# A change to a kernel

A Trainium2 kernel in Tile. Each change is traced through the code before it is run; then its result is given, and at the end why.

## The inputs

From the reference program:

~~~python
D_MODEL = 1024
BATCH = 1
SEQ = 256
DEPTH = 1
HEAD_DIM = 64
N_BRANCH = 4
BRANCH_WIDTH = D_MODEL // 2
SWA_HEADS = BRANCH_WIDTH // HEAD_DIM
SWA_KV_HEADS = SWA_HEADS // 4
SWA_WINDOW = 128
SWA_BLOCK = 128
CONV_CH = BRANCH_WIDTH
CONV_WIDTH = 31
FOX_HEADS = BRANCH_WIDTH // HEAD_DIM
FOX_QBLOCK = 128
FOX_FGATE_BIAS = 3.0
MOBA_HEADS = BRANCH_WIDTH // HEAD_DIM
MOBA_BLOCK = 256
MOBA_TOPK = 3
MOBA_QCHUNK = 128
D_FF = 2816
FFN_CONV_WIDTH = 3
REL_BUCKETS = 32
REL_MAX_DIST = 128
N_BIAS_HEADS = SWA_HEADS + MOBA_HEADS
EPS = 1e-6
NEG = -1e30
IN_SIZES = (
    SWA_HEADS * HEAD_DIM, SWA_KV_HEADS * HEAD_DIM, SWA_KV_HEADS * HEAD_DIM,
    2 * CONV_CH,
    FOX_HEADS * HEAD_DIM, FOX_HEADS * HEAD_DIM, FOX_HEADS * HEAD_DIM, FOX_HEADS,
    MOBA_HEADS * HEAD_DIM, MOBA_HEADS * HEAD_DIM, MOBA_HEADS * HEAD_DIM,
    N_BRANCH * D_MODEL,
)
D_IN = sum(IN_SIZES)
IN_SPLITS = tuple(int(s) for s in np.cumsum(IN_SIZES)[:-1])
CHUNK = 64
Q_BLOCK = 128
X_HEADS = 4
def setup_inputs(seed=0):
    out = dict(first_inputs(seed))
    for name, value in second_inputs(seed + 1).items():
        if name != "x":
            out[name + "_2"] = value
    return out
def setup_inputs(seed=0):
    import zlib
    import numpy as np
    out = dict(_drawn_inputs(seed))
    spreads = {}
    factors = {'sinks': 3.907,
     'lambda_k2_2': 3.256,
     'xattn_norm_g_2': 5.12,
     'mem_norm_g_2': 5.295,
     'b_gu_2': 47.185,
     'b_down_2': 54.216,
     'final_norm_g_2': 7.928,
     'ffn_norm_g_2': 6.332,
     'b_router_2': 8.0}
    for name, (base, spread) in spreads.items():
        noise = np.random.default_rng([zlib.crc32(name.encode()), seed]).standard_normal(out[name].shape)
        drawn = base * np.exp(spread * noise) if base else spread * noise
        out[name] = __import__('jax').numpy.asarray(drawn.astype(out[name].dtype))
    for name, factor in factors.items():
        out[name] = (out[name] * factor).astype(out[name].dtype)
    return out
~~~

## The kernel

This version passes the check below. Parts that the changes do not touch are left out, as marked.

~~~python
import math
from contextlib import ExitStack, contextmanager
import numpy as np
import concourse.bass as bass
import concourse.tile as tile
from concourse import mybir
from concourse._compat import with_exitstack
from concourse.masks import make_identity
F32 = mybir.dt.float32
F32R = mybir.dt.float32r
BF16 = mybir.dt.bfloat16
I32 = mybir.dt.int32
# ... lines 13 to 16 left out
PSUM = bass.MemoryType.PSUM
NEG = -1e30
P = 128
T = 256
D = 1024
DFF = 2816
NFC = DFF // P
NE = 32
TOPK = 4
CAP = 64
NRAW = 6
FIRST = "xnolmkpppgfhppdeijpcbaA"
LATER = "x no lm p p fg p p de hi jk p p bc Aa".split()
# ... lines 30 to 36 left out
def kernel_body(ctx: ExitStack, tc: tile.TileContext, A, out, probe=None, stop=None):
    nc = tc.nc
    V, S, G, PE = nc.vector, nc.scalar, nc.gpsimd, nc.tensor
    ld = nc.sync.dma_start
    ldc = nc.sync.dma_start
    def stopped(n):
        return stop is not None and stop == n
# ... lines 44 to 50 left out
    def behind(m):
        with ExitStack() as es:
            for ins in m.values():
                es.enter_context(tc.issue_after(ins.ins))
            yield
# ... lines 56 to 59 left out
    splitp = bs_.enter_context(tc.tile_pool(name="split", reuse_waits="tile", bufs=3))
# ... lines 61 to 71 left out
    def ps(name, tag="mm"):
        return pst["pool"].tile([P, 512], F32, tag=tag, name=name, bufs=pst["tags"][tag])
    psum_phase("b1", mm=3, sc=2, tr=2, y=1)
# ... lines 75 to 80 left out
    G.affine_select(out=cmask[:, P:], in_=cmask[:, P:], pattern=[[-1, P]], compare_op=ALU.is_ge,
                    fill=NEG, base=0, channel_multiplier=1)
# ... lines 83 to 85 left out
    G.affine_select(out=tri[:, :P], in_=tri[:, :P], pattern=[[1, P]], compare_op=ALU.is_ge,
                    fill=0.0, base=0, channel_multiplier=-1)
# ... lines 88 to 140 left out
    def kview(w, cols):
        return w[:, cols].rearrange("(k p) c -> p k c", p=P)
    def split(src, shape, eng=None):
# ... lines 144 to 160 left out
    def hilo(hi, lo, src, scale=None):
        if scale is None:
            S.copy(hi, src)
            r = V.tensor_sub(lo, src, hi.bitcast(F32))
        else:
            S.activation(hi, src, AF.Copy if isinstance(scale, float) else AF.Identity, scale=scale)
            r = V.scalar_tensor_tensor(lo, src, scale, hi.bitcast(F32), op0=ALU.mult, op1=ALU.subtract)
        return r
    def f_units(w, col0, n, nk=8):
        for c in range(0, n, 2):
            m = min(2, n - c)
            t = raw_tile([P, nk, m * P], lambda t: [(t, kview(w, slice(col0 + c * P, col0 + (c + m) * P)))])
            for i in range(m):
                yield split(t[:, :, i * P:(i + 1) * P], [P, nk, P])
    def t_units(w, col0, n, nk=8):
        for k in range(0, nk, 4):
# ... lines 177 to 179 left out
            for i in range(0, kk, 2):
                ii = min(2, kk - i)
                yield k + i, ii, split(t[:, i:i + ii, :], [P, ii, n])
    def dense_steps(act, w, col0, n, nk, evac, tag="mm"):
        po = [ps(f"dt{rawc[0]}_{b}", tag) for b in range(2)]
# ... lines 185 to 205 left out
    def sq(ss, junk, src, h, b, eng=None):
        if eng is V:
            V.scalar_tensor_tensor(junk, src, 1.0 / D, src, op0=ALU.mult, op1=ALU.mult, accum_out=ss[:, h, b:b + 1])
        else:
            S.activation(junk, src, AF.Square, scale=1.0 / 32, accum_out=ss[:, h, b:b + 1])
    def half(h):
        return slice(h * 512, (h + 1) * 512)
# ... lines 213 to 218 left out
    def scaled(xs, src, r):
        for h in range(2):
            for b in range(2):
                V.tensor_scalar(xs[:, b, half(h)], src[:, b, half(h)], r[:, b:b + 1], None, op0=ALU.mult)
    def f_pair(pool, name, tags=("ahi", "alo"), bufs=1):
        return tuple(pool.tile([P, 8, T], F32R, tag=t, name=f"{name}_{q}", bufs=bufs) for t, q in zip(tags, "hl"))
    def every(n, c):
        f = n * P * (c // n) + c % n
        return slice(f, f + n * P - n + 1, n)
    def turn(src, c2, name, pstag, diag=None, n=1):
        pt = ps(f"{name}_t{c2}", pstag)
        for i in range(2):
            for b in range(2):
                o, x = pt[:, i * T + b * P:i * T + (b + 1) * P], src[:, b, every(n, 2 * c2 + i)]
                if diag is None:
# ... lines 234 to 237 left out
    def to_f(dst, src, g, name, part=(0, 1, 2, 3), pstag="tr", diag=None):
        for c2 in part:
            pt = turn(src, c2, name, pstag, diag)
            for i in range(2):
                c = 2 * c2 + i
                r = hilo(dst[0][:, c, :], dst[1][:, c, :], pt[:, i * T:(i + 1) * T], scale=g[:, c:c + 1])
        return r
    b1 = b0
    p1 = b1.enter_context(tc.tile_pool(name="b1", reuse_waits="tile", bufs=1))
    w_in = A["w_in"][0]
    xs = pn.tile([P, 2, D], F32, tag="xs", name="h1_xs", bufs=1)
    ss = sums("h1")
    for b in range(2):
        for h in range(2):
            sq(ss, xs[:, b, half(h)], x_t[:, b, half(h)], h, b, V if h else S)
    r = rstd2(ss, 1e-6, small_r("h1"))
    dg = xs[:, :, :P]
    for b in range(2):
        V.tensor_scalar(dg[:, b, :], ident, r[:, b:b + 1], None, op0=ALU.mult)
    hact = f_pair(pn, "h1")
    h1_last = {"V": to_f(hact, x_t, vec["ln1"], "h1", diag=dg)}
    NJ = 384
    scr = nc.dram_tensor("bias_scr", (16, P, NJ), F32, kind="Internal").ap()
    scr1 = nc.dram_tensor("bias_row", (16, NJ), F32, kind="Internal").ap()
    def rel_bias():
        frev = p1.tile([16, NJ], F32, tag="xln", name="frev")
        starts = bucket_starts()
        for b in range(32):
            j0, j1 = T - starts[b + 1], T - starts[b]
            G.tensor_copy(frev[:, j0:j1], rbt[:, b:b + 1].to_broadcast([16, j1 - j0]))
        G.memset(frev[:, T:], NEG)
        G.memset(frev[0:8, 0:P], NEG)
        return frev
    def scr_steps():
        with behind({"R": last["R"]}):
            ld(scr1, frev)
        yield
        with behind({"R": last["R"]}):
            ld(scr, scr1.unsqueeze(1).to_broadcast([16, P, NJ]))
        yield
    def toeplitz(name, h0):
        t = pn.tile([P, 8, T], F32, tag="t8", name=name, bufs=2)
        with behind({"R": last["R"]}):
            ld(t, bass.AP(tensor=scr.tensor, offset=h0 * P * NJ + P - 1,
                          ap=[[NJ - 1, P], [P * NJ, 8], [1, T]]))
        return t
    frev = scr_step = None
    hconv = p1.tile([P, 4, 30 + T], F32, name="hconv")
    G.memset(hconv[:, :, 0:30], 0.0)
    def taps(c, on_v):
        def first():
            (V if on_v else G).tensor_scalar(convo[:, c, :], hconv[:, c, 0:T], vec["conv_w"][:, c:c + 1],
                                             vec["conv_b"][:, c:c + 1], op0=ALU.mult, op1=ALU.add)
        yield first
        for k in range(1, 31):
            def tap(k=k):
                w = vec["conv_w"][:, k * 4 + c:k * 4 + c + 1]
                if on_v:
                    V.scalar_tensor_tensor(convo[:, c, :], hconv[:, c, k:k + T], w, convo[:, c, :],
                                           op0=ALU.mult, op1=ALU.add)
                else:
                    if not prod:
                        prod.append(p1.tile([P, T + 272], F32, tag="xln", name="prod"))
                    G.tensor_scalar(prod[0][:, :T], hconv[:, c, k:k + T], w, 0.0, op0=ALU.mult, op1=ALU.add)
                    G.tensor_add(convo[:, c, :], convo[:, c, :], prod[0][:, :T])
            yield tap
    convo = p1.tile([P, 4, T], F32, tag="convo", name="convo")
    prod = []
    on_v = [(c, f) for c in (3,) for f in taps(c, True)]
    on_g = [(c, f) for c in (0,1,2) for f in taps(c, False)]
    ready = [-1]
    def fill(n):
        for i in range(n):
            for q in (on_g, on_v) if i % 3 == 2 else (on_g,):
                if q and q[0][0] <= ready[0]:
                    q.pop(0)[1]()
    def ub_chunks():
        nonlocal frev, scr_step
        for c in range(0, 4, 1):
            t = raw_tile([P, 8, 2, P], lambda t: [
                (t[:, :, 0, :], kview(w_in, slice(768 + c * P, 768 + (c + 1) * P))),
                (t[:, :, 1, :], kview(w_in, slice(1280 + c * P, 1280 + (c + 1) * P)))])
            ua = split(t[:, :, 0, :], [P, 8, P], None if c else G)
            pa = ps(f"ub_a{c}")
            mm3_f(pa[:, :T], ua, hact, 8)
            ug = split(t[:, :, 1, :], [P, 8, P], None if c else G)
            if c == 0:
                with behind({"lo": last["lo"]}):
                    frev = rel_bias()
                scr_step = scr_steps()
            pg = ps(f"ub_g{c}")
            mm3_f(pg[:, :T], ug, hact, 8)
            th = small.tile([P, T], F32, tag="th", name=f"ubth{c}")
            S.activation(th, pg[:, :T], AF.Tanh, scale=0.5)
            V.scalar_tensor_tensor(hconv[:, c, 30:], th, 1.0, pa[:, :T], op0=ALU.add, op1=ALU.mult)
            if c == 1:
                finish_vecs(v1, small)
                V.tensor_scalar(vec["conv_w"], vec["conv_w"], 0.5, None, op0=ALU.mult)
            if c >= 1:
                ready[0] = c
                fill(8)
    ub_chunks()
    NA, NV = 136, 1160
    vt = p1.tile([P, 2, NV - NA], F32, tag="memt", name="vt")
    vaf = prod[0][:, T:T + 2 * NA].rearrange("p (b c) -> p b c", b=2)
    VA, FC, VC, VD = 0, 128, 136, 648
    def vcols(b, c, w):
        return vaf[:, b, c:c + w] if c < NA else vt[:, b, c - NA:c - NA + w]
    tcols = [(0, 128, 640), (128, 8, 3328), (136, 512, 2816), (648, 512, 4360)]
    for g0, g1 in ((0, 388), (388, 774), (774, 1160)):
        n = g1 - g0
        po = [ps(f"tg{g0}_{b}") for b in range(2)]
        for k0 in range(0, 8, 4):
            def pieces(t):
                r = []
                for d0, w, s0 in tcols:
                    a, b = max(d0, g0), min(d0 + w, g1)
                    if a < b:
                        src = w_in[k0 * P:(k0 + 4) * P, s0 + a - d0:s0 + b - d0]
                        r.append((t[:, :, a - g0:b - g0], src.rearrange("(k p) c -> p k c", p=P)))
                return r
            t = raw_tile([P, 4, n], pieces)
            if (g0, k0) == (388, 0):
                next(scr_step)
            if (g0, k0) == (0, 0):
                next(scr_step)
            for i in range(0, 4, 2):
                u = split(t[:, i:i + 2, :], [P, 2, n])
                for ii in range(2):
                    k = k0 + i + ii
                    for b in range(2):
                        mm3_t(po[b][:, :n], (hact[0][:, :, b * P:(b + 1) * P], hact[1][:, :, b * P:(b + 1) * P]),
                              k, u, ii, k == 0, k == 7)
                fill(3)
        for b in range(2):
            for a, z in ((g0, min(NA, g1)), (max(g0, NA), g1)):
                if a < z:
                    S.copy(vcols(b, a, z - a), po[b][:, a - g0:z - g0])
    def qk_group(name, col0, n, scale_n):
        t = pn.tile([P, n, T], F32, tag="k8", name=name, bufs=2)
        for c, u in enumerate(f_units(w_in, col0, n)):
            po = ps(f"{name}{c}")
            mm3_f(po[:, :T], u, hact, 8)
            S.activation(t[:, c, :], po[:, :T], AF.Copy, scale=0.125 if c < scale_n else 1.0)
            fill(4)
        return t
    def swa_qk():
        t = pn.tile([P, 5, T], F32, tag="k8", name="swaqk", bufs=2)
        tr = [raw_tile([P, 8, 2, P], lambda t_: [
            (t_[:, :, 0, :], kview(w_in, slice(h * P, (h + 1) * P))),
            (t_[:, :, 1, :], kview(w_in, slice((h + 2) * P, (h + 3) * P)))]) for h in range(2)]
        for c in range(4):
            h, o = divmod(c, 2)
            u = split(tr[h][:, :, :, o * 64:(o + 1) * 64], [P, 8, 2, 64])
            u = (u[0].rearrange("p k a b -> p k (a b)"), u[1].rearrange("p k a b -> p k (a b)"))
            po = ps(f"swaq{c}")
            mm3_f(po[:, :T], u, hact, 8)
            S.activation(t[:, c, :], po[:, :T], AF.Copy, scale=0.125)
            fill(4)
        for u in f_units(w_in, 512, 1):
            po = ps("swak")
            mm3_f(po[:, :T], u, hact, 8)
            S.copy(t[:, 4, :], po[:, :T])
            fill(4)
        return t
    def attention(name, qk, kchunk, vcol, bias, sink=None, extra=None, cq=None):
        yh = p1.tile([P, 4, T], F32R, tag="yh", name=f"{name}_yh", bufs=3)
        yl = p1.tile([P, 4, T], F32R, tag="yl", name=f"{name}_yl", bufs=3)
        for p in range(4):
            nm = small.tile([P, 4], F32, tag="nm", name=f"{name}nm{p}", bufs=3)
            den = small.tile([P, 4], F32, tag="den", name=f"{name}den{p}", bufs=3)
            pt_ = {}
            for b in (1, 0):
                n = (b + 1) * P
                sc = [ps(f"{name}s{p}{b}{j}", "sc") for j in range(2)]
                for j in range(2):
                    PE.matmul(sc[j][:, :n], qk[j * 64:(j + 1) * 64, p, b * P:(b + 1) * P],
                              qk[j * 64:(j + 1) * 64, kchunk(p), 0:n], start=True, stop=extra is None)
                for j in range(2):
                    if extra is not None:
                        extra(sc[j], p, j, b)
                    i = 2 * j + b
                    nl = small.tile([P, T], F32, tag="nl", name=f"{name}nl{p}{b}{j}", bufs=2)
                    V.tensor_tensor_reduce(out=nl[:, :n], in0=sc[j][:, :n], in1=bias(p, j)[:, T - n:],
                                           scale=-1.0, scalar=sink[0](p, j) if sink else 3.0e38,
                                           op0=ALU.add, op1=ALU.min, accum_out=nm[:, i:i + 1])
                    eb = nm[:, i:i + 1]
                    if cq is not None:
                        cc = small.tile([P, 2], F32, tag="cc", name=f"{name}cc{p}{b}{j}", bufs=4)
                        V.tensor_sub(cc[:, 0:1], cq(p, j, b), eb)
                        V.tensor_sub(cc[:, 1:2], cq(p, j, b), cc[:, 0:1])
                        eb = cc[:, 1:2]
                    pm = small.tile([P, T], F32, tag="pm", name=f"{name}pm{p}{b}{j}", bufs=5)
                    S.activation(pm[:, :n], nl[:, :n], AF.Exp, bias=eb, scale=-1.0,
                                 accum_out=den[:, i:i + 1])
                    pt_[j, b] = pm
            if sink is not None:
# ... lines 435 to 456 left out
            hilo(yh[:, p, :], yl[:, p, :], py[:, :T])
        return yh, yl
# ... lines 459 to 484 left out
    V.tensor_scalar(ab, ab, 1.0, None, op0=ALU.add)
    S.activation(lg, ab, AF.Ln)
    V.tensor_scalar(y0, y0, 0.0, None, op0=ALU.min)
# ... lines 488 to 499 left out
    for q in range(3):
        rows_ = slice(32 * q, 32 * q + 8)
        G.tensor_copy(pick[rows_, :], ident[rows_, rows_])
        for b in range(2):
            G.tensor_copy(nlr[:, b, rows_], nlf[:, b * 8:(b + 1) * 8])
# ... lines 505 to 510 left out
        V.tensor_sub(crest[:72], crp[:72, :T], crow[:72])
        V.tensor_copy(crow[32:40], crest[32:40])
        V.tensor_copy(crow[64:72], crest[64:72])
        V.tensor_sub(crest[64:72], crest[64:72], crow[64:72])
        V.tensor_copy(crow[64:72], crest[64:72])
    def fox_extra(sc, p, j, b):
        h = 2 * p + j
        n = (b + 1) * P
        PE.matmul(sc[:, :n], pick[:72, h:h + 1].to_broadcast([72, P]), crow[:72, :n], start=False, stop=True)
    yc = attention("fox", qc, lambda p: 4 + p, lambda p, j: VC + 64 * (2 * p + j),
                   lambda p, j: cmask, extra=fox_extra,
                   cq=lambda p, j, b: cqt[:, b * 8 + 2 * p + j:b * 8 + 2 * p + j + 1])
    qd = qk_group("mobaqk", 3336, 8, 4)
    toep_d = toeplitz("toep_d", 8)
    yd = attention("moba", qd, lambda p: 4 + p, lambda p, j: VD + 64 * (2 * p + j),
                   lambda p, j: toep_d[:, 2 * p + j, :])
    merged = pn.tile([P, 8, T], F32, tag="xs", name="merged", bufs=1)
    def gate_proj(n, y, first):
        gu = f_units(w_in, 4872 + n * D, 8)
        wb = A["w_br"][0, n]
        for d2 in range(4):
            cols = slice(d2 * T, (d2 + 1) * T)
            for i in range(2):
                d = 2 * d2 + i
                u = next(gu)
                pg = ps(f"g{n}_{d}")
                mm3_f(pg[:, :T], u, hact, 8)
                tg = small.tile([P, T], F32, tag="th", name=f"tg{n}_{d}")
                S.activation(tg, pg[:, :T], AF.Tanh, scale=0.5, bias=vec["b_gate"][:, n * 8 + d:n * 8 + d + 1])
                if i == 0:
                    if n == 0:
                        def pieces(t):
                            return [(t[j * 64:(j + 1) * 64], wb[j * T:(j + 1) * T, cols].rearrange(
                                "(k p) c -> p k c", p=64)) for j in range(2)]
                    else:
                        def pieces(t):
                            return [(t, kview(wb, cols))]
                    t = raw_tile([P, 4, T], pieces)
                    up = split(t, [P, 4, T])
                pp = ps(f"p{n}_{d}")
                mm3_f(pp[:, :T], (up[0][:, :, i * P:(i + 1) * P], up[1][:, :, i * P:(i + 1) * P]), y, 4)
                if first:
                    V.scalar_tensor_tensor(merged[:, d, :], tg, 1.0, pp[:, :T], op0=ALU.add, op1=ALU.mult)
                else:
                    V.scalar_tensor_tensor(tg, tg, 1.0, pp[:, :T], op0=ALU.add, op1=ALU.mult)
                    G.tensor_add(merged[:, d, :], merged[:, d, :], tg)
                fill(4)
    for v in (v3, v2, v4):
        finish_vecs(v, pn)
    finish_vecs(v5)
    for nm in ("fw0", "fw1", "fw2", "fb"):
        V.tensor_scalar(vec[nm][:, :NFC], vec[nm][:, :NFC], 0.5, None, op0=ALU.mult)
    V.tensor_scalar(vec["subln"], vec["subln"], 1.0 - LAM_INIT, None, op0=ALU.mult)
    V.tensor_mul(vec["fgattn"], vec["fgattn"], vec["attn"])
    V.tensor_scalar(vec["b_gate"], vec["b_gate"], 0.5, None, op0=ALU.mult)
    V.tensor_scalar(vec["cln_g"], vec["cln_g"], 0.5, None, op0=ALU.mult)
    V.tensor_scalar(vec["cln_b"], vec["cln_b"], 0.5, None, op0=ALU.mult)
    gate_proj(0, ya, True)
    fill(200)
    xln = p1.tile([P, 2, 512], F32, tag="xln", name="xln")
    for b in range(2):
        pt = ps(f"cl{b}", "tr")
        for c in range(4):
            PE.transpose(pt[:, c * P:(c + 1) * P], convo[:, c, b * P:(b + 1) * P], ident)
        bs = small.tile([P, 6], F32, tag="bs", name=f"bs{b}")
        mv = small.tile([P, 2], F32, tag="mv", name=f"mv{b}")
        V.bn_stats(out=bs, in_=pt)
        V.bn_aggr(out=mv, in_=bs)
        r = rstd_of(mv[:, 1:2], 1.0, 1e-6)
        V.tensor_scalar(xln[:, b, :], pt, mv[:, 0:1], r, op0=ALU.subtract, op1=ALU.mult)
    yb = (p1.tile([P, 4, T], F32R, tag="yh", name="yb_h", bufs=3),
          p1.tile([P, 4, T], F32R, tag="yl", name="yb_l", bufs=3))
    for c in range(4):
        pt = ps(f"clt{c}", "tr")
        for b in range(2):
            PE.transpose(pt[:, b * P:(b + 1) * P], xln[:, b, c * P:(c + 1) * P], ident)
        hb = small.tile([P, T], F32, tag="hb", name=f"hb{c}")
        S.activation(hb, pt[:, :T], AF.Identity, scale=vec["cln_g"][:, c:c + 1], bias=vec["cln_b"][:, c:c + 1])
        th = small.tile([P, T], F32, tag="th", name=f"clth{c}")
        S.activation(th, hb, AF.Tanh)
        V.scalar_tensor_tensor(hb, th, 1.0, hb, op0=ALU.add, op1=ALU.mult)
        hilo(yb[0][:, c, :], yb[1][:, c, :], hb)
    gate_proj(2, yc, False)
    gate_proj(3, yd, False)
    mem_t = p1.tile([P, 2, D], F32, tag="memt", name="mem_t")
    for b in range(2):
        ld(mem_t[:, b, :], A["mem_2"][0, b * P:(b + 1) * P, :])
    mj = p1.tile([P, D], F32, tag="convo", name="mj")
    ss = sums("hm")
    for b in range(2):
        for h in range(2):
            sq(ss, mj[:, half(h)], mem_t[:, b, half(h)], h, b, V if h else S)
    scaled(mem_t, mem_t, rstd2(ss, 1e-5, small_r("hm")))
    hm = f_pair(pn, "hm", ("t8", "t8"), 2)
    to_f(hm, mem_t, vec["memn"], "hm")
    mk = pn.tile([P, 8, T], F32, tag="k8", name="mk", bufs=2)
    mv_ = pn.tile([P, 2, D], F32, tag="k8", name="mv_", bufs=2)
    wkv = A["w_ckv_2"][0]
    def mem_k_units():
        for c, u in enumerate(f_units(wkv, 0, 8)):
            po = ps(f"mk{c}")
            mm3_f(po[:, :T], u, hm, 8)
            S.copy(mk[:, c, :], po[:, :T])
            yield
    def mem_v(h):
        return dense_steps(hm, wkv, D + h * 512, 512, 8,
                           lambda b, po: S.copy(mv_[:, b, h * 512:(h + 1) * 512], po))
    def chain(*gens):
        for g in gens:
            yield from g
    def go(g, n=99):
        for _ in range(n):
            if next(g, g) is g:
                return
    gate_proj(1, yb, False)
    for nm, y in (("ya", ya), ("yb", yb), ("yc", yc), ("yd", yd)):
        pr(nm + "h", y[0].bitcast(F32))
        pr(nm + "l", y[1].bitcast(F32))
    mg = (pn.tile([P, 8, T], F32R, tag="ahi", name="mg_h"), pn.tile([P, 8, T], F32R, tag="alo", name="mg_l"))
    for c in range(8):
        hilo(mg[0][:, c, :], mg[1][:, c, :], merged[:, c, :], scale=0.5)
    def add_x(h, ss, junk=None):
        def f(b, po):
            V.tensor_add(x_t[:, b, half(h)], po, x_t[:, b, half(h)])
            sq(ss, ps(f"jk{rawc[0]}", "y") if junk is None else junk[:, b, half(h)], x_t[:, b, half(h)], h, b)
# ... lines 636 to 646 left out
    psum_phase("b2", mm=3, da=4, tr=1)
# ... lines 648 to 685 left out
        V.tensor_scalar(kk, kk, MAGIC, None, op0=ALU.add)
        V.tensor_scalar(kk, kk, MAGIC, None, op0=ALU.subtract)
# ... lines 688 to 707 left out
    iota_s = const.tile([P, CAP], F32, name="iota_s")
    stri = const.tile([P, T], BF16, name="stri")
    bgu = const.tile([P, 16, NE], F32, name="bgu")
    def expert_constants():
        ld(wr.rearrange("p (k j) e -> p k (j e)", j=2), A["w_router_2"][0].rearrange("(k p j) e -> p k (j e)", p=P, j=2))
        ld(brt, A["b_router_2"].broadcast_to([P, NE]))
        G.iota(iota_s, pattern=[[1, CAP]], base=1, channel_multiplier=0, allow_small_or_imprecise_dtypes=True)
# ... lines 715 to 725 left out
    def ff_conv(u, cc, name):
        po = ps(name)
        mm3_f(po[:, :T], u, h2, 8)
        o = small.tile([P, T], F32, tag="ffu", name=name + "o", bufs=4)
        last["S"] = S.activation(o, po[:, :T], AF.Identity, scale=vec["fw2"][:, cc:cc + 1],
                                 bias=vec["fb"][:, cc:cc + 1])
        for tap, sh in (("fw1", 1), ("fw0", 2)):
            last["V"] = V.scalar_tensor_tensor(o[:, sh:], po[:, :T - sh], vec[tap][:, cc:cc + 1], o[:, sh:],
                                               op0=ALU.mult, op1=ALU.add)
# ... lines 735 to 742 left out
    for c in range(NFC):
        if c == 8:
            with behind(early):
                rotary_in()
            rotary = rotary_and_lambda()
        if c >= 8:
            with behind(mark()):
                go(rotary, 1)
        if c == 12:
            with behind(mark()):
# ... lines 753 to 755 left out
        if c == 16:
            with behind(mark()):
# ... lines 758 to 762 left out
        V.scalar_tensor_tensor(g, th, 1.0, g, op0=ALU.add, op1=ALU.mult)
        last["G"] = G.tensor_mul(g, g, v)
        act = tuple(p2.tile([P, 1, T], F32R, tag=f"fa{q}", name=f"fa{q}{c}", bufs=3) for q in "hl")
        hilo(act[0][:, 0, :], act[1][:, 0, :], g)
# ... lines 767 to 771 left out
        prev = (c, act, split(rd_[:, c % 2:c % 2 + 1, :], [P, 1, D]))
# ... lines 773 to 779 left out
    for h in range(2):
        for b in range(2):
            V.tensor_add(x_t[:, b, half(h)], dacc[h][b], x_t[:, b, half(h)])
            sq(ss, xs[:, b, half(h)], x_t[:, b, half(h)], h, b)
    psum_phase("b3", mm=3, sc=2, tr=2, y=1)
# ... lines 785 to 787 left out
    with behind({"V": lo_end}):
        for h in range(2):
            for b in range(2):
                V.scalar_tensor_tensor(xs[:, b, half(h)], xs[:, b, half(h)], 1.0, gb_2[:, half(h)], op0=ALU.mult,
# ... lines 792 to 808 left out
    w_gu, w_dn2 = A["w_gu_2"][0], A["w_down_2"][0]
# ... lines 810 to 832 left out
    def turn_qk(w):
        for c2 in range(2):
# ... lines 835 to 840 left out
            S.activation(qkT[:, w, c2 * 2:c2 * 2 + 2, :].rearrange("p a t -> p (a t)"), pt, AF.Copy,
                         scale=0.125 if w == 0 else 1.0)
    def ev_qk(w):
        def ev(b, po):
            S.activation(qkt[:, b, w * 8:(w + 1) * 8, :].rearrange("p a d -> p (a d)"), po, AF.Copy,
                         scale=r12[:, b:b + 1])
# ... lines 847 to 865 left out
    vdd = dense_steps(h3, w2, 1536, 512, 8,
                      lambda b, po: S.activation(vd_[:, b, :], po, AF.Copy, scale=r12[:, b:b + 1]))
# ... lines 868 to 874 left out
    def softmax_rows(sc, n, mask, nm, den, name):
        nl = small.tile([P, T], F32, tag="nl", name=f"{name}nl", bufs=3)
        V.tensor_tensor_reduce(out=nl[:, :n], in0=sc, in1=mask, scale=-1.0, scalar=3.0e38,
                               op0=ALU.add, op1=ALU.min, accum_out=nm)
        pm = small.tile([P, T], F32, tag="pm", name=f"{name}pm", bufs=8)
        S.activation(pm[:, :n], nl[:, :n], AF.Exp, bias=nm, scale=-1.0, accum_out=den)
# ... lines 881 to 916 left out
        po = ps(f"do{h}", "y")
# ... lines 918 to 931 left out
    def d_out(h):
# ... lines 933 to 935 left out
        hilo(mix[0][:, 4 + h, :], mix[1][:, 4 + h, :], pt[:, :T], scale=vec["subln"])
# ... lines 937 to 954 left out
    def pool_out():
        wp_raw = raw_tile([P, 4, P], lambda t: [(t, A["w_pool_2"][0].rearrange("g c d -> c g d"))])
        wp = split(wp_raw, [P, 4, P])
        for g_ in range(4):
            ah = small.tile([P, 1, T], F32R, tag="pah", name=f"pah{g_}")
            al = small.tile([P, 1, T], F32R, tag="pal", name=f"pal{g_}")
            hilo(ah[:, 0, :], al[:, 0, :], pm_[:, g_, :])
            po = ps(f"pp{g_}")
            mm3_f(po[:, :T], (wp[0][:, g_:g_ + 1, :], wp[1][:, g_:g_ + 1, :]), (ah, al), 1)
            hilo(mix[0][:, g_, :], mix[1][:, g_, :], po[:, :T], scale=vec["pscale"][:, g_:g_ + 1])
# ... lines 965 to 1016 left out
    def cq_ev(c, po):
        S.activation(cq_[:, c, :], po[:, :T], AF.Copy, scale=1.0 / 16)
    def cq_unit(c):
        po = ps(f"cq{c}")
# ... lines 1021 to 1025 left out
    for c, u, po in first:
        mm3_f(po[:, :T], part_k(u, 0, 4), part_k(h4, 0, 4), 4, last=False)
    to_f(h4, x_t, vec["xattn"], "h4", part=(2, 3))
    for c, u, po in first:
        mm3_f(po[:, :T], part_k(u, 4, 8), part_k(h4, 4, 8), 4, first=False)
        cq_ev(c, po)
    def c_scores(h):
# ... lines 1033 to 1035 left out
        for b in range(2):
# ... lines 1037 to 1043 left out
            S.activation(pm, sc[:, :T], AF.Exp, bias=nm[:, 2 + b:3 + b], scale=r4[:, b:b + 1],
# ... lines 1045 to 1047 left out
            pms.append(pm)
# ... lines 1049 to 1056 left out
    def c_values(h):
        pts = hd[h]["pts"]
        for i in range(2):
# ... lines 1060 to 1064 left out
            hilo(co[0][:, c, :], co[1][:, c, :], po[:, :T])
# ... lines 1066 to 1093 left out
    def router_turn(part):
        for c2 in part:
            pt = turn(x_t, c2, "mt", "tr", n=2)
            for i in range(2):
                c = 2 * c2 + i
                if i == 0:
                    S.activation(hT[:, c, :], pt[:, i * T:(i + 1) * T], AF.Copy, scale=ffn_g(c))
# ... lines 1101 to 1114 left out
        last["V"] = V.scalar_tensor_tensor(lg[:, b, :], rlg[b][:, :NE], rm[:, b:b + 1], brt,
                                           op0=ALU.mult, op1=ALU.add)
# ... lines 1117 to 1121 left out
    psum_phase("moe", acc=4, mm=2, tr=1, y=1)
    mp = ctx.enter_context(tc.tile_pool(name="moe", reuse_waits="tile", bufs=1))
# ... lines 1124 to 1128 left out
    acc = [[ps(f"acc{b}{h}", "acc") for h in range(2)] for b in range(2)]
    ident_b = mp.tile([P, P], BF16, name="ident_b")
    G.tensor_copy(ident_b, ident)
    def seed(b):
        for h in range(2):
            PE.matmul(acc[b][h], ident, x_t[:, b, half(h)], start=True, stop=False)
# ... lines 1135 to 1140 left out
        V.max(out=t8[:, b, :], in_=lg[:, b, :])
# ... lines 1142 to 1144 left out
        V.match_replace(out=lx[:, b, :], in_to_replace=t8[:, b, :], in_values=lg[:, b, :], imm_value=-3.0e38)
    with nc.allow_low_precision(reason="0 or 1"):
        V.tensor_tensor(selb, lx, lg, op=ALU.not_equal)
# ... lines 1148 to 1155 left out
    def gates():
# ... lines 1157 to 1163 left out
        gateh = small.tile([P, 2, GR, CAP], F32, tag="SX", name="gateh", bufs=1).rearrange(
            "p b o s -> p (b o s)")[:, :2 * NE].rearrange("p (b e) -> p b e", b=2)
        V.tensor_scalar(gateh, gate, 0.5, None, op0=ALU.mult)
# ... lines 1167 to 1180 left out
        V.reduce_max(out=cmax, in_=cnt_ps[:, 0:NE], axis=AX.X)
        V.tensor_copy(cnt_i[:, NE:NE + 1], cmax)
    yh, yl, sT = (mp.tile([P, w], F32R, name=t) for t, w in (("yh", 512), ("yl", 512), ("sT", T)))
    u_ = mp.tile([P, 2, 4, CAP], F32, name="u_")
    bd = {}
    def load_b_down():
        bd["t"], _ = slot_tile("p")
        for h in range(2):
            ld(bd["t"][h * NE:(h + 1) * NE, :512], A["b_down_2"][0, :, half(h)])
# ... lines 1190 to 1196 left out
    def add_b_down():
        for b in range(2):
            for h in range(2):
                rows_ = slice(h * NE, (h + 1) * NE)
                PE.matmul(acc[b][h], bd["t"][rows_, 512 + b * P:512 + (b + 1) * P], bd["t"][rows_, :512],
                          start=False, stop=False, tile_position=(h * NE, 0))
    def one_hot(pos_cols, n, name):
        s_ = small.tile([P, 2, n, 2, CAP], BF16, tag="S_", name=f"S{name}", bufs=1)
        io = iota_s.unsqueeze(1).unsqueeze(1).to_broadcast([P, n, 2, CAP])
        for b in range(2):
            pos = pos_cols[:, b, :].unsqueeze(2).unsqueeze(3).to_broadcast([P, n, 2, CAP])
            V.tensor_tensor(s_[:, b], io, pos, op=ALU.is_equal)
        return s_
    def norm_hot(pos_cols, n, name):
        s_ = small.tile([P, 2, n, CAP], F32, tag="SX", name=f"SX{name}", bufs=1)
        for b in range(2):
            for o in range(n):
                last["V"] = V.tensor_scalar(s_[:, b, o, :], iota_s, pos_cols[:, b, o:o + 1], rm[:, b:b + 1],
                                            op0=ALU.is_equal, op1=ALU.mult)
        return s_
    def turn_slots(s_, g3, name):
        pt = ps(f"st{name}", "tr")
# ... lines 1219 to 1222 left out
        S.copy(sT, pt[:, :T])
        gs_ = small.tile([P, 1], F32, tag="gslot", name=f"gslot{name}")
        V.tensor_reduce(out=gs_, in_=pt[:, T:T + 6], axis=AX.X, op=ALU.add)
        return gs_
    def gather(s_, n, name, xg=None):
        if xg is None:
            xg = small.tile([P, 8, n * CAP], F32, tag="xg", name=f"xg{name}", bufs=1)
        def chunk(c, on_v=False, tag="tr"):
            po = ps(f"xg{name}_{c}", tag)
            for b in range(2):
                PE.matmul(po[:, :n * CAP], x_t[:, b, every(2, c)], s_[:, b].rearrange("p o s -> p (o s)"),
                          start=b == 0, stop=b == 1)
            if on_v:
                V.tensor_scalar(xg[:, c, :], po[:, :n * CAP], ffn_g(c), None, op0=ALU.mult)
            else:
                S.activation(xg[:, c, :], po[:, :n * CAP], AF.Copy, scale=ffn_g(c))
        def four(h, tag="tr"):
            po = ps(f"xg{name}_h{h}", tag)
            w = n * CAP
# ... lines 1242 to 1251 left out
    def slot_tile(only=None):
        rawc[0] += 1
        if only is None:
            if slot[0] == len(FIRST):
                places.close()
                slots.update({c: ctx.enter_context(tc.tile_pool(name=f"raw_{c}", reuse_waits="tile", bufs=1))
                              for c in sorted(LATER) if len(c) == 2})
            n = slot[0] - len(FIRST)
            only = FIRST[slot[0]] if n < 0 else LATER[n % len(LATER)]
            slot[0] += 1
        wide = only == "x" or len(only) == 2
        return slots[only].tile([P, (2 + 2 * wide) * D], F32, tag="raw", name=f"raw{rawc[0]}"), 1 + wide
    def in_turn(t, src):
        if "D" in last and slot[0] < 32:
            with behind({"D": last["D"]}):
                last["D"] = ld(t, src)
        else:
            last["D"] = ld(t, src)
    def pieces_of(src, n, done=(), to=slot_tile, split=()):
        got = dict(done)
        def wt(k):
            if k not in got:
# ... lines 1274 to 1277 left out
                rows_ = src[n * m * P:n * (m + 1) * P, :].rearrange("(p j) c -> p j c", j=n)
                for a, b in split if k and split else ((0, r),):
                    in_turn(t[:, a:b, :], rows_[:, j + a:j + b, :])
# ... lines 1281 to 1286 left out
    def load_dn(src, **kw):
        return pieces_of(src, 4, **kw)
    def all_of(wt):
        for k in range(8):
            wt(k)
        return wt
    def gu_product(wt, xg, col, name, between=None):
        pgu = [ps(f"gu{name}_{n}") for n in range(2)]
        m = {}
        for k in range(8):
            with behind(m):
                for f in (between or {}).get(k, ()):
                    f()
            w = wt(k)
            for n in range(2):
                for cg in range(2):
                    m["P"] = PE.matmul(pgu[n][cg * CAP:(cg + 1) * CAP, :], xg[:, k, col:col + CAP],
                              w[:, cg * D + n * 512:cg * D + (n + 1) * 512], start=k == 0, stop=k == 7)
        return pgu
    def gu_out(pgu, name, gs=None):
        if gs is None:
# ... lines 1308 to 1311 left out
    def swiglu(gs, bcol, name, u_=u_):
        def make(h, tag="tr"):
# ... lines 1314 to 1319 left out
            u = u_[:, h]
            V.tensor_tensor(g_, pv[:, :, 0, :],
                            bcol[:, 4 * h:4 * h + 4].unsqueeze(2).to_broadcast([P, 4, CAP]), op=ALU.add)
            V.tensor_tensor(u, pv[:, :, 1, :],
                            bcol[:, 8 + 4 * h:12 + 4 * h].unsqueeze(2).to_broadcast([P, 4, CAP]), op=ALU.add)
            V.tensor_scalar(g_, g_, 7.0, None, op0=ALU.min)
            V.tensor_scalar(u, u, 7.0, -7.0, op0=ALU.min, op1=ALU.max)
            S.activation(t_, g_, AF.Tanh, scale=0.851)
# ... lines 1328 to 1330 left out
    def dn_product(wt, gslot, name, u_=u_, tag="y", between=None):
        po = ps(f"dn{name}", tag)
        m = {}
        for k in range(8):
            with behind(m):
                for f in (between or {}).get(k, ()):
                    f()
            w = wt(k)
            for cg in range(2):
                m["P"] = PE.matmul(po[cg * CAP:(cg + 1) * CAP, :], u_[:, k // 4, k % 4, :],
                          w[:, cg * 512:(cg + 1) * 512], start=k == 0, stop=k == 7)
        hilo(yh, yl, po, scale=gslot() if callable(gslot) else gslot)
    def scatter(stop=False, after=None):
        for b in range(2):
            for y in (yh, yl):
                for h in range(2):
                    rows_ = slice(h * CAP, (h + 1) * CAP)
                    PE.matmul(acc[b][h], sT[rows_, b * P:(b + 1) * P], y[rows_, :], start=False,
                              stop=stop and y is yl)
            if after:
                after(b)
    GR = 2
    EOVER = NE - 3
    e0, e1 = NE - 2, NE - 1
    st = {}
    def group(g):
        pos_cols = pos1[:, :, g * GR:(g + 1) * GR]
        st["xg"], *how = gather(norm_hot(pos_cols, GR, f"g{g}"), GR, f"g{g}")
        return how
    def hot(e):
        st["hot"] = one_hot(pos1[:, :, e:e + 1], 1, f"e{e}")[:, :, 0]
    def slots_of(e):
        st["gslot", e] = turn_slots(st["hot"], gate3[:, :, e, :], f"e{e}")
# ... lines 1364 to 1366 left out
    first[1].append(lambda: seed(1))
    g0_ = gu0[0].rearrange("p (j c) -> p j c", j=2)
    gs = gu_out(gu_product(load_gu(w_gu[0], done={k: g0_[:, k, :] for k in range(2)}), st["xg"], 0, "e0", first), "e0")
    with behind({"V": last["V"]}):
        gates()
    def overflow():
        turn_ = [0]
        wsl, _ = slot_tile()
        def to():
            turn_[0] ^= 1
            return wsl[:, 2 * D * turn_[0]:2 * D * (turn_[0] + 1)], 1
        oxg = st["keep"][:, D:D + D // 2].rearrange("p (c s) -> p c s", c=8)
        uo = st["keep"][:, D + D // 2:2 * D].rearrange("p (h c s) -> p h c s", h=2, c=4)
        most = nc.values_load(cnt_i[0:1, NE:NE + 1], min_val=0, max_val=T)
        with tc.If(most > CAP):
            with tc.For_i(0, NE, 1) as e:
                ne = nc.values_load(cnt_i[0:1, bass.ds(e, 1)], min_val=0, max_val=T)
                with tc.If(ne > CAP):
                    pc = small.tile([P, 2, 1], F32, tag="pc", name="pc", bufs=1)
                    gc = small.tile([P, 2, 3], BF16, tag="gc", name="gc", bufs=1)
                    bc = small.tile([P, 16], F32, tag="bc", name="bc", bufs=1)
                    V.tensor_copy(pc, pos1[:, :, bass.ds(e, 1)])
                    V.tensor_copy(gc, gate3[:, :, bass.ds(e, 1), :].rearrange("p b o q -> p b (o q)"))
                    V.tensor_copy(bc, bgu[:, :, bass.ds(e, 1)].rearrange("p c o -> p (c o)"))
                    for blk in range(1, T // CAP):
                        V.tensor_scalar(pc, pc, float(CAP), None, op0=ALU.subtract)
                        _, chunk, _ = gather(norm_hot(pc, 1, f"o{blk}"), 1, f"o{blk}", oxg)
                        s_ = one_hot(pc, 1, f"o{blk}")
                        gslot = turn_slots(s_[:, :, 0], gc, f"o{blk}")
                        wg = w_gu[bass.ds(e, 1)].rearrange("o k c -> (o k) c")
                        wd = w_dn2[bass.ds(e, 1)].rearrange("o k c -> (o k) c")
                        g0 = gu_out(gu_product(load_gu(wg, to=to), oxg, 0, f"o{blk}",
                                               {k: [lambda k=k: chunk(k)] for k in range(8)}), f"o{blk}")
                        make = swiglu(g0, bc, f"o{blk}", uo)
                        make(0)
                        make(1)
                        dn_product(load_dn(wd, to=to), gslot, f"o{blk}", u_=uo)
                        scatter()
    for e in range(NE - 2):
        make = swiglu(gs, bgu[:, :, e], f"e{e}")
        between = {2: [lambda: make(0), lambda: make(1, "y")], 5: []}
        if e:
            between[5].append(scatter)
        if e < EOVER:
            hot(e)
            between[5].append(lambda: slots_of(e))
        pgu = gu_product(load_gu(w_gu[e + 1]), st["xg"], ((e + 1) % GR) * CAP, f"e{e + 1}", between)
        wd = load_dn(w_dn2[e])
        if e == EOVER:
            break
        gs = gu_out(pgu, f"e{e + 1}")
        if e == 15:
            load_b_down()
        if e == 2:
            counts()
        between = {}
        if e % GR == 0:
            _, four = group(e // GR + 1)
            between = {4: [lambda: four(0), lambda: four(1, "mm")]}
        if e == 15:
            between = {4: [gates_down], 6: [add_b_down]}
        dn_product(wd, st["gslot", e], f"e{e}", between=between)
    all_of(wd)
    wg1 = all_of(load_gu(w_gu[e1]))
    wd0, wd1 = all_of(load_dn(w_dn2[e0])), all_of(load_dn(w_dn2[e1], split=((0, 2), (2, 3), (3, 4))))
    st["keep"], _ = slot_tile()
    gs = gu_out(pgu, f"e{e0}", st["keep"][:, :D])
    gb2 = st["keep"][:, 2 * D:3 * D]
    ldc(gb2, A["final_norm_g_2"].unsqueeze(0).broadcast_to([P, D]))
    overflow()
    hot(EOVER)
    slots_of(EOVER)
    u0, u1 = (st["keep"][:, c:c + D // 2].rearrange("p (h c s) -> p h c s", h=2, c=4) for c in (D + D // 2, 3 * D))
    make0 = swiglu(gs, bgu[:, :, e0], f"e{e0}", u0)
    dn_product(wd, st["gslot", EOVER], f"e{EOVER}", between={4: [lambda: make0(0), lambda: make0(1, "mm")]})
    hot(e0)
    gs = gu_out(gu_product(wg1, st["xg"], (e1 % GR) * CAP, f"e{e1}",
                           {4: [scatter, lambda: slots_of(e0)]}), f"e{e1}")
    make1 = swiglu(gs, bgu[:, :, e1], f"e{e1}", u1)
    hot(e1)
    dn_product(wd0, st["gslot", e0], f"e{e0}", u_=u0, between={4: [lambda: make1(0), lambda: make1(1, "mm")]})
    dn_product(wd1, lambda: st["gslot", e1], f"e{e1}", u_=u1, tag="mm",
               between={2: [scatter], 4: [lambda: slots_of(e1)]})
    ssl = mp.tile([P, 3, 2], F32, name="ssl")
    junk = x_t[:, 0, :]
    outs = (st["keep"][:, 3 * D:], x_t[:, 1, :])
    def finish(b):
        for h in range(2):
            sq(ssl, junk[:, half(h)], acc[b][h], h, b)
            V.tensor_tensor(outs[b][:, half(1 - h)], acc[b][1 - h], gb2[:, half(1 - h)], op=ALU.mult)
        r = ssl[:, 2, b:b + 1]
        V.scalar_tensor_tensor(r, ssl[:, 0, b:b + 1], 1e-5, ssl[:, 1, b:b + 1], op0=ALU.add, op1=ALU.add)
        G.tensor_tensor(r, r, nhalf[:, :1], op=ALU.pow)
        for h in range(2):
            o = outs[b][:, half(h)]
            if b and h:
                S.activation(o, o, AF.Copy, scale=r)
            else:
                V.tensor_scalar(o, o, r, None, op0=ALU.mult)
            ld(out[0, b * P:(b + 1) * P, half(h)], o)
    scatter(True, finish)
_INS = ['x', 'ln1_g', 'w_in', 'b_gate', 'b_fgate', 'sinks', 'conv_w', 'conv_b', 'conv_ln_g', 'conv_ln_b', 'w_br',
        'w_out', 'ln2_g', 'w_up', 'ffn_conv_w', 'ffn_conv_b', 'w_down', 'rel_bias', 'final_g', 'positions_2',
        'mem_2', 'attn_norm_g_2', 'w_in_2', 'w_pool_2', 'pool_scale_2', 'lambda_q1_2', 'lambda_k1_2',
        'lambda_q2_2', 'lambda_k2_2', 'subln_g_2', 'w_out_2', 'xattn_norm_g_2', 'mem_norm_g_2', 'w_cq_2',
        'w_ckv_2', 'w_co_2', 'ffn_norm_g_2', 'w_router_2', 'b_router_2', 'w_gu_2', 'b_gu_2', 'w_down_2',
        'b_down_2', 'final_norm_g_2']
def kernel(**inputs):
    import numpy as _np
    import concourse.bacc as _bacc
    import concourse.tile as _tile
    from concourse import mybir as _mybir
    from concourse.bass_utils import run_bass_kernel_spmd as _run
    nc = _bacc.Bacc("TRN2", target_bir_lowering=False, num_devices=1,
                     dynamic_dma_scratch_size=1024)
    arrays, aps = {}, {}
    for name in _INS:
        a = _np.ascontiguousarray(inputs[name])
        arrays[f"in_{name}_dram"] = a
        aps[name] = nc.dram_tensor(f"in_{name}_dram", a.shape, _mybir.dt.from_np(a.dtype),
                                   kind="ExternalInput").ap()
    o = nc.dram_tensor("out_0_dram", (1, T, D), F32, kind="ExternalOutput").ap()
    with _tile.TileContext(nc) as tc:
        kernel_body(tc, aps, o)
    r = _run(nc, [arrays], core_ids=[0])
    return r.results[0]["out_0_dram"]
~~~

## The check

Each version is built for the chip and then run in the instruction-level simulator with its race detector on. The run must end, and the outputs must be finite and agree with the reference within bounds. A version can fail by a data race, a semaphore race, a deadlock, NaN or inf, wrong values, a read of memory that it has not written, or a refusal by the build. The simulator fills memory that was never written with NaN and refuses most reads of bytes that still belong to an earlier tile. Tile gives a tile its slot at its first write; tiles of one tag take their slots in the order in which the code first writes them, while other ready work may be reordered; a deadlock over slots is found when the kernel is built.

## Change 1, to the kernel above

~~~diff
--- before.py
+++ after.py
@@ -1428,7 +1428,15 @@
         dn_product(wd, st["gslot", e], f"e{e}", between=between)
     all_of(wd)
     wg1 = all_of(load_gu(w_gu[e1]))
-    wd0, wd1 = all_of(load_dn(w_dn2[e0])), all_of(load_dn(w_dn2[e1], split=((0, 2), (2, 3), (3, 4))))
+    wd0 = all_of(load_dn(w_dn2[e0]))
+    wd1 = []
+    for h in range(2):
+        t = slot_tile()[0].rearrange("p (m j c) -> p m j c", m=2, j=4)
+        for m in range(2):
+            rows_ = w_dn2[e1][4 * m * P:4 * (m + 1) * P, half(h)].rearrange("(p j) c -> p j c", j=4)
+            for a, b in ((0, 2), (2, 3), (3, 4)) if h and m else ((0, 4),):
+                in_turn(t[:, m, a:b, :], rows_[:, a:b, :])
+        wd1.append(t)
     st["keep"], _ = slot_tile()
     gs = gu_out(pgu, f"e{e0}", st["keep"][:, :D])
     gb2 = st["keep"][:, 2 * D:3 * D]
@@ -1445,26 +1453,47 @@
     make1 = swiglu(gs, bgu[:, :, e1], f"e{e1}", u1)
     hot(e1)
     dn_product(wd0, st["gslot", e0], f"e{e0}", u_=u0, between={4: [lambda: make1(0), lambda: make1(1, "mm")]})
-    dn_product(wd1, lambda: st["gslot", e1], f"e{e1}", u_=u1, tag="mm",
-               between={2: [scatter], 4: [lambda: slots_of(e1)]})
     ssl = mp.tile([P, 3, 2], F32, name="ssl")
     junk = x_t[:, 0, :]
     outs = (st["keep"][:, 3 * D:], x_t[:, 1, :])
+    def last_product(h, tag, between):
+        po = ps(f"dnl{h}", tag)
+        m = {}
+        for k in range(8):
+            with behind(m):
+                for f in between.get(k, ()):
+                    f()
+            for q in range(2):
+                m["P"] = PE.matmul(po[q * CAP:(q + 1) * CAP, :T], u1[:, k // 4, k % 4, :],
+                                   wd1[h][:, k // 4, k % 4, q * T:(q + 1) * T], start=k == 0, stop=k == 7)
+        cols = slice(h * T, (h + 1) * T)
+        hilo(yh[:, cols], yl[:, cols], po[:, :T], scale=st["gslot", e1])
+    def last_scatter(h, after):
+        for b in range(2):
+            for y in (yh, yl):
+                for q in range(2):
+                    rows_ = slice(q * CAP, (q + 1) * CAP)
+                    PE.matmul(acc[b][h][:, q * T:(q + 1) * T], sT[rows_, b * P:(b + 1) * P],
+                              y[rows_, h * T:(h + 1) * T], start=False, stop=y is yl and q == 1)
+            after(b)
+    def squares(b, h):
+        sq(ssl, junk[:, half(h)], acc[b][h], h, b)
+        V.tensor_tensor(outs[b][:, half(h)], acc[b][h], gb2[:, half(h)], op=ALU.mult)
     def finish(b):
-        for h in range(2):
-            sq(ssl, junk[:, half(h)], acc[b][h], h, b)
-            V.tensor_tensor(outs[b][:, half(1 - h)], acc[b][1 - h], gb2[:, half(1 - h)], op=ALU.mult)
+        squares(b, 1)
         r = ssl[:, 2, b:b + 1]
         V.scalar_tensor_tensor(r, ssl[:, 0, b:b + 1], 1e-5, ssl[:, 1, b:b + 1], op0=ALU.add, op1=ALU.add)
         G.tensor_tensor(r, r, nhalf[:, :1], op=ALU.pow)
         for h in range(2):
             o = outs[b][:, half(h)]
-            if b and h:
+            if b and not h:
                 S.activation(o, o, AF.Copy, scale=r)
             else:
                 V.tensor_scalar(o, o, r, None, op0=ALU.mult)
             ld(out[0, b * P:(b + 1) * P, half(h)], o)
-    scatter(True, finish)
+    last_product(0, "mm", {2: [scatter], 4: [lambda: slots_of(e1)]})
+    last_product(1, "y", {4: [lambda: last_scatter(0, lambda b: squares(b, 0))]})
+    last_scatter(1, finish)
 _INS = ['x', 'ln1_g', 'w_in', 'b_gate', 'b_fgate', 'sinks', 'conv_w', 'conv_b', 'conv_ln_g', 'conv_ln_b', 'w_br',
         'w_out', 'ln2_g', 'w_up', 'ffn_conv_w', 'ffn_conv_b', 'w_down', 'rel_bias', 'final_g', 'positions_2',
         'mem_2', 'attn_norm_g_2', 'w_in_2', 'w_pool_2', 'pool_scale_2', 'lambda_q1_2', 'lambda_k1_2',
~~~

### Trace

1. The hunks in order, with no judgement.
 - Load hunk: `wd1` was `all_of(load_dn(w_dn2[e1], split=...))`. It becomes a list of two slot tiles, one per column half `h`, each viewed as `p (m j c)` with m=2, j=4 and filled by `in_turn`.
 - Removed `dn_product(wd1, ...)`: one PSUM tile of tag "mm", 512 columns, with `scatter` at k=2 and `slots_of(e1)` at k=4.
 - New `last_product(h, tag, between)`: `po[q*CAP:(q+1)*CAP, :T]`, operands `u1` and `wd1[h]`, output to 256-column parts of `yh`/`yl`.
 - New `last_scatter(h, after)`: `acc[b][h][:, q*T:(q+1)*T]` from `sT` and `y` rows of half q.
 - New `squares(b, h)`: writes `junk`, `ssl` and `outs[b][:, half(h)]`. `finish` calls it only for h=1, and the ScalarE scaling moves to h=0.
 - Calls: product 0 (tag "mm"), product 1 (tag "y") with `last_scatter(0, squares(b, 0))` at k=4, then `last_scatter(1, finish)`.

2. Are the two slots wide enough for `c`=512? FIRST has 23 entries, one of 4D and 22 of 2D. LATER has 15 entries: x no lm p p fg p p de hi jk p p bc Aa. A gate/up expert needs 16D and a down expert 8D. `gu0` is created in unprinted lines, but its j=2 view of 2D columns fits the 4D "x".
 - gu(0) takes x n o l m k p; gu(1) takes p p g f h p p d; dn(0) takes e i j p.
 - gu(2) takes c b a A x no; dn(1) takes lm p p; gu(3) takes fg p p de hi; dn(2) takes jk p p; gu(4) takes bc Aa x no. From there it repeats every two experts.
 - dn(29) takes lm p p, gu(31) takes fg p p de hi, dn(30) takes jk p p. The next two are bc and Aa, 4096 floats each, and 4096 = 2*4*512. The old split ending at row 4 also needs a 4-row tile, and `keep` then lands on x. Slot count is unchanged, so this closes.

3. Is the weight layout right? `rows_` covers rows 512m+4p+j and columns of `half(h)`, shape [128, 4, 512]. `t[:, m, a:b, :]` matches for (0,4), (0,2), (2,3) and (3,4). Row block k=4m+j meets `u1[:, k//4, k%4, :]`, as in the old n=4 loader. All 8 row blocks of both halves are written before the products.

4. Does the product cover the right columns? For h=1, q=1, k=7: `u1[:, 1, 3, :]` is [128, 64], the rhs is `wd1[1][:, 1, 3, 256:512]`, and the output is partitions 64-127, columns 0-255. That is global columns 768-1023. q=0 and q=1 write different quadrants, so each k=0 `start=True` clears only its own bits. `st["gslot", e1]` is set at k=4 of product 0, before its `hilo`. `yh[:, 0:256]` then holds half 0 and `yh[:, 256:512]` half 1. Correct.

5. Does `sT` change too early? In product 0, `scatter` at k=2 reads `sT`, `yh` and `yl` of e0; `slots_of(e1)` at k=4 rewrites `sT`; `hilo` after k=7 rewrites `yh[:, 0:256]`. Product 1 at k=4 scatters half 0 from that. Its own `hilo` writes columns 256-511. The order holds.

6. Tags: "mm" has 2 buffers and product 0 needs one. "y" has 1, last held by the e0 product and ended by its `hilo`. Product 1 holds "y" while `last_scatter(0)` and `squares` allocate no PSUM tile. No slot cycle here.

7. `last_scatter` and PE row tiles. The old scatter put rows 0-63 only into `acc[b][0]` and rows 64-127 only into `acc[b][1]`. The new loop at h=0, b=0, `yh` issues q=0 (rows 0-63) and q=1 (rows 64-127) back to back, both into `acc[0][0]`, all 128 output partitions, columns 0-255 and 256-511. Do disjoint columns save it? The Trainium skill's PSUM page says that TensorE writes from different row tiles of one tiling mode into one bank and quadrant raise PSUM_COLLISION, and software must separate them. Tile gives two TensorE writes queue order only, which is not enough across row tiles. No line separates the pair. This is a real hazard on the chip; whether the race detector flags two instructions of one queue is not shown.

8. Stop flags: q=0 columns end with `stop=False`. The same page says `last_mm` has no observable effect, so the sums in the bank are unaffected.

9. `squares(b, 0)` at k=4 of product 1. It writes `outs[b][:, half(0)]`. For b=0, `outs[0]` is `st["keep"][:, 3 * D:]`, so the write covers keep columns 3D to 3D+511. Who else owns those bytes? `u0, u1 = (st["keep"][:, c:c + D // 2]... for c in (D + D // 2, 3 * D))` gives `u1` = keep columns 3D to 3D+511, viewed (h c s) with 2*4*64 = 512. The ranges are identical.

10. Is `u1` dead by then? In `last_product(1, "y", ...)` trips k=0..3 read `u1[:, 0, 0..3, :]`, keep columns 3D to 3D+255. At k=4 the callbacks run before that trip's matmuls: `last_scatter(0)` issues four matmuls for b=0 and then calls `squares(0, 0)`, whose `V.tensor_tensor(outs[0][:, half(0)], acc[0][0], gb2[:, half(0)], op=ALU.mult)` rewrites all 512 columns. Only afterwards do k=4..7 read `u1[:, 1, 0..3, :]`, columns 3D+256 to 3D+511.

11. Could ordering rescue the old values? The write precedes the k=4..7 reads in trace order, so Tile records a read after write and makes those matmuls wait for it. `behind(m)` adds only an edge to a PE matmul. So the matmuls always read `acc * gb2` in place of the activations. Both are finite F32, and the tile is the same `keep`, so neither a NaN nor a stale-tile refusal arises. In the old code `finish` ran after every `u1` read.

12. How large is the effect? Half the contraction of expert 31's down product for columns 512-1023 uses final-norm-weighted residuals (`final_norm_g_2` scaled by 7.928) instead of the gated activations. It enters `acc[b][1]` of every token routed to expert 31, then its sum of squares, so all columns of those rows shift. `max`/`min` clamps no longer bound it.

13. Other writes: `junk` half 0 is x_t[:, 0, 0:512] and `outs[1]` is x_t[:, 1, :]; the last `gather` reading `x_t` is earlier, so these close. `gb2` at keep 2D to 3D is untouched. `ssl` columns (0,b) and (1,b) are both written before `r`.

14. Weighing: the overwrite of `u1` is certain on every schedule and gives finite wrong numbers. The row-tile pair in step 7 is second; it would surface as a bank conflict only if the checker models same-queue row tiles. The forecast is wrong values.

Verdict before the run: it gives wrong values (chance of passing: 3 in 100).

### Result

The version failed with a data race.

~~~text
PsumBankConflict: PSUM bank conflict (core 0): PE WRITE(acc00_8476) and the earlier PE WRITE(acc00_8476) both use PSUM bank 0, partitions 0-31, and nothing orders them: the earlier instruction is PE instruction #7395 and engine PE is only synchronized with PE instructions through #7386. PSUM collision: two Tensor Engine matmuls from different row tiles (stationary operands at SBUF partitions 0 and 64, tiling mode 64x128) write the same PSUM bank quadrant (partitions 0-127 and 0-127) without ordering. The PE array runs different row tiles of one tiling mode concurrently; on trn2 this is NRT error 1004 (PSUM_COLLISION) at 4 or more fp32 columns per matmul and silently wrong sums at 1-2 columns.
Prior Instruction I-13170 :  PE Matmult wait:S[Activation_49]>=884 out=[dt.float32@acc00_8476_set:[[512, 128], [1, 256]]] in=[dt.float32r@yh_8504_set:[[512, 64], [1, 256]], dt.float32r@sT_8506_set:[[256, 64], [1, 128]]] start_tensor_calc=False stop_tensor_calc=False tile_size=(64, 128) tile_position=(0, 0) 
Current Instruction I-13171 :  PE Matmult out=[dt.float32@acc00_8476_set+256:[[512, 128], [1, 256]]] in=[dt.float32r@yh_8504_set+32768:[[512, 64], [1, 256]], dt.float32r@sT_8506_set+16384:[[256, 64], [1, 128]]] start_tensor_calc=False stop_tensor_calc=False tile_size=(64, 128) tile_position=(64, 0) 
~~~

## Trying a fix

Step 7 found the collision: I-13170 at `tile_position=(0, 0)` and I-13171 at (64, 0) are the q=0 and q=1 matmuls of `last_scatter(0)`, b=0, `yh`, both on `acc00_8476`. Each bank needs one row tile only. Steps 9 to 11 found a second fault, `outs[0]` over `u1`; it needs dead columns.

~~~diff
--- before.py
+++ after.py
@@ -1456,7 +1456,8 @@
     ssl = mp.tile([P, 3, 2], F32, name="ssl")
     junk = x_t[:, 0, :]
-    outs = (st["keep"][:, 3 * D:], x_t[:, 1, :])
+    outs = (st["keep"][:, :D], x_t[:, 1, :])
     def last_product(h, tag, between):
         po = ps(f"dnl{h}", tag)
+        rows_ = slice(h * CAP, (h + 1) * CAP)
         m = {}
         for k in range(8):
@@ -1464,16 +1465,12 @@
                 for f in between.get(k, ()):
                     f()
-            for q in range(2):
-                m["P"] = PE.matmul(po[q * CAP:(q + 1) * CAP, :T], u1[:, k // 4, k % 4, :],
-                                   wd1[h][:, k // 4, k % 4, q * T:(q + 1) * T], start=k == 0, stop=k == 7)
-        cols = slice(h * T, (h + 1) * T)
-        hilo(yh[:, cols], yl[:, cols], po[:, :T], scale=st["gslot", e1])
+            m["P"] = PE.matmul(po[rows_, :], u1[:, k // 4, k % 4, :], wd1[h][:, k // 4, k % 4, :],
+                               start=k == 0, stop=k == 7)
+        hilo(yh[rows_, :], yl[rows_, :], po[rows_, :], scale=st["gslot", e1][rows_, :])
     def last_scatter(h, after):
         for b in range(2):
             for y in (yh, yl):
-                for q in range(2):
-                    rows_ = slice(q * CAP, (q + 1) * CAP)
-                    PE.matmul(acc[b][h][:, q * T:(q + 1) * T], sT[rows_, b * P:(b + 1) * P],
-                              y[rows_, h * T:(h + 1) * T], start=False, stop=y is yl and q == 1)
+                rows_ = slice(h * CAP, (h + 1) * CAP)
+                PE.matmul(acc[b][h], sT[rows_, b * P:(b + 1) * P], y[rows_, :], start=False, stop=y is yl)
             after(b)
     def squares(b, h):
~~~

Half h now lives on partitions 64h to 64h+63, so row tile h writes only `acc[b][h]`, as in `scatter`, and all 512 columns per half are kept. `outs[0]` moves to keep columns 0 to D-1, last read by `make0`, so `u1` survives product 1. Slots and PSUM tags are unchanged. The remaining risk is the left-out lines of `turn_slots`, which must leave both halves of `gslot` and `sT` holding the slots, as the old scatter required. Chance of passing: 88 in 100.

The patched version passed the check.

The run confirms that the patched version passes, though it was not run on a chip. In `last_scatter`, row tile h now writes only bank `acc[b][h]`, so the patch cures the collision. One row tile per bank is one way to meet the rule, not a need: a wait between the two row tiles would meet it too. It keeps the overlap of product 1 with half 0, but gives up the paired column tiles of each k trip. That `make0` is the last reader of keep columns 0 to D-1 rests partly on left-out lines of `swiglu`. The `outs[0]` hunk was not run alone.

## Why change 1 failed

The deciding rule is in the message and also on the Trainium skill's PSUM page: different row tiles of one tiling mode may not write one bank and quadrant concurrently, and software must separate them. Disjoint columns do not help, because the unit is the bank within a quadrant and the bank's 512 fp32 columns all belong to it.

Before the change, `scatter` sent rows 0-63 always to `acc[b][0]` and rows 64-127 always to `acc[b][1]`, so neighbouring matmuls of different row tiles used different banks.

The second fault has its own rule: a buffer that a later product still reads may not serve as an output. Before the change `finish` ran after every read of `u1`, which made the shared columns harmless.

A chip would be harmed too: the matmuls are wide enough for the reported error.

The trace in hindsight. Step 7 found the exact pair, but step 14 ranked it second and forecast wrong values, where the run ended with a data race. It said that the pair "would surface as a bank conflict only if the checker models same-queue row tiles". That set a stated chip rule aside, although the check runs a race detector and a data race is among the ways to fail.

Order was not compared either. The second matmul of `last_scatter(0, ...)` precedes the first `squares(0, 0)`, so the collision comes before the overwrite, and wrong values could only appear in the final comparison.

The second fault, of steps 9 to 12, stands by the code, but its effect was never run. The patched version lacks it, since `outs[0]` no longer shares columns with `u1`.

To carry over. When matmuls with a contraction of 64 rows or fewer are regrouped, list stationary start partition and output bank and quadrants for each pair with no wait or explicit drain between them. Two different row tiles of one mode in the same bank and quadrant, with no wait or explicit drain between them, are a fault even with disjoint columns and one queue, and a stated collision rule should not be discounted because the checker's coverage is unknown.
